# A change to a kernel

A Trainium2 kernel in Tile for eight cores. Each change is traced through the code before it is run; then its result is given, and at the end why.

## The inputs

From the reference program:

~~~python
D_MODEL = 2048
BATCH = 1
SEQ = 512
DEPTH = 2
GRID_W = 64
CTX_LEN = 256
HEAD_DIM = 128
Q_BLOCK = 128
ROPE_BASE = 10000.0
EPS = 1e-6
NEG_INF = -1e30
A_HEADS = 8
A_QK_DIM = 64
A_V_DIM = 128
B_HEADS = 8
B_KV_HEADS = 2
WINDOW = 128
NBAND = (WINDOW + Q_BLOCK - 1) // Q_BLOCK
PAD = NBAND * Q_BLOCK
BAND = (2 * NBAND + 1) * Q_BLOCK
C_HEADS = 8
C_KV_HEADS = 2
D_HEADS = 8
D_Q_RANK = 512
D_KV_RANK = 256
D_NOPE = 128
D_ROPE = 64
D_V = 128
A_Q = A_HEADS * 2 * A_QK_DIM
A_K = A_HEADS * 2 * A_QK_DIM
A_V = A_HEADS * A_V_DIM
A_IN = A_Q + A_K + A_V
B_Q = B_HEADS * HEAD_DIM
B_K = B_KV_HEADS * HEAD_DIM
B_V = B_KV_HEADS * HEAD_DIM
B_IN = B_Q + B_K + B_V
C_Q = C_HEADS * HEAD_DIM
C_K = C_KV_HEADS * HEAD_DIM
C_V = C_KV_HEADS * HEAD_DIM
C_IN = C_Q + C_K + C_V
D_IN = D_Q_RANK + D_KV_RANK + D_ROPE
MIX_WIDTH = A_HEADS * A_V_DIM + B_HEADS * HEAD_DIM
EVEN_IN = A_IN + B_IN + MIX_WIDTH
ODD_IN = C_IN + D_IN + MIX_WIDTH
N_EVEN = (DEPTH + 1) // 2
N_ODD = DEPTH // 2
def setup_float32(seed: int = 0) -> dict:
    key = jax.random.key(0)
    ks = jax.random.split(key, 23)
    n = lambda k, shape, s: jax.random.normal(k, shape, jnp.float32) * s
    gain = lambda k, shape: 1.0 + 0.02 * jax.random.normal(k, shape, jnp.float32)
    return {
        "x": n(ks[0], (BATCH, SEQ, D_MODEL), 1.0),
        "c": n(ks[1], (BATCH, D_MODEL), 1.0),
        "ctx": n(ks[2], (BATCH, CTX_LEN, D_MODEL), 1.0),
        "c_ctx": n(ks[3], (D_MODEL,), 1.0),
        "w_mod": n(ks[4], (DEPTH, D_MODEL, 3 * D_MODEL), 0.5 * D_MODEL ** -0.5),
        "b_mod": n(ks[5], (DEPTH, 3 * D_MODEL), 0.01),
        "norm_g": gain(ks[6], (DEPTH, D_MODEL)),
        "w_o": n(ks[7], (DEPTH, MIX_WIDTH, D_MODEL), MIX_WIDTH ** -0.5),
        "final_g": gain(ks[8], (D_MODEL,)),
        "e_w_in": n(ks[9], (N_EVEN, D_MODEL, EVEN_IN), D_MODEL ** -0.5),
        "a_lam_q1": n(ks[10], (N_EVEN, A_QK_DIM), 0.1),
        "a_lam_k1": n(ks[11], (N_EVEN, A_QK_DIM), 0.1),
        "a_lam_q2": n(ks[12], (N_EVEN, A_QK_DIM), 0.1),
        "a_lam_k2": n(ks[13], (N_EVEN, A_QK_DIM), 0.1),
        "a_sub_g": gain(ks[14], (N_EVEN, A_V_DIM)),
        "b_sink": n(ks[15], (N_EVEN, B_HEADS), 1.0),
        "o_w_in": n(ks[16], (N_ODD, D_MODEL, ODD_IN), D_MODEL ** -0.5),
        "c_q_g": gain(ks[17], (N_ODD, HEAD_DIM)),
        "c_k_g": gain(ks[18], (N_ODD, HEAD_DIM)),
        "d_q_a_g": gain(ks[19], (N_ODD, D_Q_RANK)),
        "d_kv_a_g": gain(ks[20], (N_ODD, D_KV_RANK)),
        "d_w_q_b": n(ks[21], (N_ODD, D_Q_RANK, D_HEADS * (D_NOPE + D_ROPE)), D_Q_RANK ** -0.5),
        "d_w_kv_b": n(ks[22], (N_ODD, D_KV_RANK, D_HEADS * (D_NOPE + D_V)), D_KV_RANK ** -0.5),
    }
def setup_float32(seed=0):
    import zlib
    import numpy as np
    out = dict(_drawn_inputs(seed))
    spreads = {}
    factors = {'b_mod': 8.0,
     'norm_g': 8.0,
     'final_g': 23.87,
     'a_lam_q1': 8.0,
     'a_lam_k1': 3.508,
     'a_lam_q2': 200.0,
     'a_lam_k2': 3.92,
     'a_sub_g': 8.0,
     'b_sink': 8.0,
     'c_q_g': 8.0,
     'c_k_g': 8.0,
     'd_q_a_g': 8.0,
     'd_kv_a_g': 8.0,
     'd_w_q_b': 5.155}
    for name, (base, spread) in spreads.items():
        noise = np.random.default_rng([zlib.crc32(name.encode()), seed]).standard_normal(out[name].shape)
        drawn = base * np.exp(spread * noise) if base else spread * noise
        out[name] = __import__('jax').numpy.asarray(drawn.astype(out[name].dtype))
    for name, factor in factors.items():
        out[name] = (out[name] * factor).astype(out[name].dtype)
    return out
def setup_inputs():
    return {k: jnp.asarray(v).astype(jnp.bfloat16) for k, v in setup_float32(0).items()}
~~~

## The kernel

This version passes the check below. Parts that the changes do not touch are left out, as marked.

~~~python
import math
import ml_dtypes
import numpy as np
import concourse.tile as tile
from concourse import bass, mybir
F32 = mybir.dt.float32
BF = mybir.dt.bfloat16
HF = mybir.dt.float16
ACT = mybir.ActivationFunctionType
ALU = mybir.AluOpType
AX = mybir.AxisListType
EPS = 1e-6
GROUPS = [list(range(8))]
MASKED = -1e30
def input_shard_spec():
    cores = ("core_a", "core_b", "hbm")
    return {
        "x": (None, None, cores),
        "ctx": (None, None, cores),
        "w_o": (None, None, cores),
        "norm_g": (None, cores),
        "final_g": (cores,),
    }
def _bc(a, d, n):
    shape = list(a.shape)
    shape[d] = n
    return a.broadcast_to(shape)
def _angles(dim):
    rows = 512 // 64
    row = np.repeat(np.arange(rows), 64).astype(np.float32)
    col = np.tile(np.arange(64), rows).astype(np.float32)
    n = dim // 4
    inv = (np.float32(10000.0) ** (-np.arange(n, dtype=np.float32) / np.float32(n))).astype(np.float32)
    ang = np.concatenate([row[:, None] * inv[None], col[:, None] * inv[None]], axis=-1)
    return np.cos(ang).astype(np.float32), np.sin(ang).astype(np.float32)
# ... lines 36 to 56 left out
def kernel(tc, ins, outs):
# ... lines 58 to 66 left out
    ident_d = nc.inline_tensor(np.eye(128, dtype=np.float32).astype(bf), "ident")
# ... lines 68 to 77 left out
    with ExitStack() as es:
# ... lines 79 to 90 left out
        def order(*engines):
            manual.clear()
            manual.update(engines)
            region[0].__exit__(None, None, None)
            region[0] = tc.manual_schedule(engines={getattr(mybir.EngineType, e) for e in engines})
            region[0].__enter__()
        def scores():
            return psc.tile([128, 1024], F32, name="sc")
        def pj():
            return ppj.tile([128, 1024], F32, name="pj")
        def tps(dt=HF):
            return ptp.tile([128, 1024], dt, name="tps")
        def ops():
            return po.tile([128, 512], F32, name="ops")
        loads = []
        wait_load = mybir.DependencyInfo(mybir.DependencyClass.Sync, mybir.DependencyReason.DATA)
        def kslices(dst, src):
            return nc.sync.dma_start(out=dst, in_=src.rearrange("(k p) n -> p k n", p=128))
        def load_after(i, prev):
            tc.add_manual_dep(i.ins, prev.ins.name, wait_load, reason="pace")
        def paced(dst, src):
            nk, n = dst.shape[1], dst.shape[2]
            step = nk if nk * n <= 1024 else max(2, 2048 // n)
            for k in range(0, nk, step):
                e = min(nk, k + step)
                i = kslices(dst[:, k:e, :], src[128 * k:128 * e, :])
                if len(loads) > 1:
                    tc.add_manual_dep(i.ins, loads[-2].ins.name, wait_load, reason="pace")
                loads.append(i)
        class Filler:
            def __init__(self):
                self.gens = []
                self.post = []
                self.clock = 0.0
                self.done = 0
            def add(self, *gens):
                self.gens.extend(gens)
            def later(self, us, fn):
                self.post.append([self.clock + us, fn])
            def spend(self, us):
                self.clock += us
                for p in list(self.post):
                    if p[0] <= self.clock:
                        self.post.remove(p)
                        p[1]()
            def step(self):
                try:
                    self.spend(next(self.gens[0]))
                except StopIteration:
                    self.gens.pop(0)
                    self.done += 1
            def run(self, us):
                end = self.clock + us
                while self.clock < end and self.gens:
                    self.step()
                self.spend(max(0.0, end - self.clock))
            def until(self, n):
                while self.done < n:
                    self.step()
            def drain(self):
                while self.gens:
                    self.step()
                while self.post:
                    self.spend(0.5)
        cvec = cp.tile([128, 2, 16], BF, name="cvec")
        nc.scalar.dma_start(out=cvec[:, 0, :], in_=ins["c"][0].rearrange("(p k) -> p k", k=16))
        nc.scalar.dma_start(out=cvec[:, 1, :], in_=ins["c_ctx"][:].rearrange("(p k) -> p k", k=16))
        identb = cp.tile([128, 128], BF, name="identb")
        nc.scalar.dma_start(out=identb[:], in_=ident_d[:])
        vrow = ap.tile([106, 128], BF, name="kvs")
# ... lines 161 to 164 left out
        def load_wm(name, parts):
            t = wp.tile([128, 16, len(parts), 256], BF, name=name)
            for i, (l, sec) in enumerate(parts):
                nc.sync.dma_start(
                    out=t[:, :, i, :],
                    in_=ins["w_mod"][l][:, bass.ds(psp * 256 + 2048 * sec, 256)].rearrange("(p k) n -> p k n", k=16))
            return t
        xnat = ap.tile([128, 6, 256], BF, name="xnat")
# ... lines 173 to 176 left out
        W0a = wp.tile([128, 16, 4, 128], BF, name="t4")
        def load_a(s):
            return kslices(W0a[:, :, s, :], w0[:, bass.ds(psp * 128 + 1024 * s, 128)])
        load_a(2)
        ident = cp.tile([128, 128], HF, name="ident")
        nc.vector.tensor_copy(ident[:], identb[:])
        identf = cp.tile([128, 128], F32, name="identf")
        nc.vector.tensor_copy(identf[:], identb[:])
        onesb = cp.tile([128, 1], HF, name="onesb")
        nc.vector.memset(onesb[:], 1.0)
        onesf = cp.tile([128, 128], F32, name="onesf")
        nc.vector.memset(onesf[:], 1.0)
        mhalf = cp.tile([128, 8], F32, name="mhalf")
        nc.vector.memset(mhalf[:], -0.5)
        def rsqrt(dst, src):
            n = src.shape[1]
            nc.gpsimd.tensor_tensor(out=dst, in0=src, in1=mhalf[0:src.shape[0], 0:n], op=ALU.pow)
        def block(outs_, n, stream=None):
            return tc.collective(replica_groups=GROUPS, shared_outs=outs_, sems=n, stream=stream)
        def bcast(cc, i, dst, src, pat="R p f -> S p R f"):
            inc = cc.remote_dma_broadcast_einops(dst, src, remote_sem=cc.sems[i], repeat=pat)
            cc.wait_inc(cc.sems[i], inc, acquire=[dst])
        def allgather(dst, src, stream=None):
            with block([dst], 1, stream) as cc:
                bcast(cc, 0, dst, src)
        cth = cp.tile([128, 2, 16], F32, name="cth")
# ... lines 203 to 205 left out
        cs = cp.tile([128, 16, 2, 2], HF, name="cs")
# ... lines 207 to 209 left out
        vT = cp.tile([128, 106], F32, name="vT")
        bm = cp.tile([128, 6, 2], F32, name="bm")
        def load_vT():
            t_ = tps(BF)
            nc.tensor.transpose(t_[:, 0:106], vrow[:], identb[0:106, 0:106])
            nc.vector.tensor_copy(vT[:], t_[:, 0:106])
            nc.vector.tensor_copy(bm[:], vT[:, 0:96].rearrange("p (a j) -> p a j", j=16)[:, :, bass.ds(pdve * 2, 2)])
        modT = cp.tile([128, 12, 2], F32, name="modT")
        def mod_mm(ps, c0, wm, i, t):
            for k in range(16):
                nc.tensor.matmul(ps[:, c0:c0 + 4], lhsT=wm[:, k, i, 128 * t:128 * t + 128],
                                 rhs=cs[:, k].rearrange("p h v -> p (h v)"), start=(k == 0), stop=(k == 15))
        def mod_fin(ps, c0, j):
            m = sp.tile([128, 4], F32, name="mod_s")
            nc.vector.tensor_copy(m[:], ps[:, c0:c0 + 4])
            nc.vector.scalar_tensor_tensor(out=modT[:, j, :], in0=m[:, 0:2], scalar=bm[:, (j // 6) * 3 + j % 3, (j // 3) % 2:(j // 3) % 2 + 1], in1=m[:, 2:4],
                                           op0=ALU.add, op1=ALU.add)
        acol = cp.tile([128, 2, 2, 2], F32, name="acol")
        def mod_cols(l, t):
            nc.vector.tensor_scalar(acol[:, l, t, :], modT[:, l * 6 + t * 3 + 1, :], 1.0,
                                    vT[:, 96 + 2 * l + t:97 + 2 * l + t], op0=ALU.add, op1=ALU.mult)
        xT = ap.tile([128, 2, 768], F32, name="xT")
        sq = ap.tile([128, 2, 768], HF, name="sq")
# ... lines 233 to 238 left out
        def stats_send(cc, i, got, n, first=0):
            ps = scores()
            for d0 in range(0, n, 512):
                d1 = min(n, d0 + 512)
                for t in range(2):
                    nc.tensor.matmul(ps[0:1, d0:d1], lhsT=onesb[:], rhs=sq[:, t, first + d0:first + d1], start=(t == 0),
                                     stop=(t == 1))
            row = tp.tile([1, 768], F32, name="gth", bufs=1)
            nc.scalar.copy(row[:, 0:n], ps[0:1, 0:n])
            bcast(cc, i, got[:, 0:n], row[:, 0:n], "R v f -> S (R v) f")
        def stats_got():
            return tp.tile([8, 768], F32, name="rowg", bufs=1)
        def stats_rstd(got, n):
            ps = ops()
            for j in range(n // 128):
                nc.tensor.matmul(ps[:, j:j + 1], lhsT=got[:, 128 * j:128 * j + 128], rhs=onesf[0:8, 0:1],
                                 start=True, stop=True)
            m = sp.tile([128, 8], F32, name="rs_m")
            nc.vector.tensor_scalar(m[:, 0:n // 128], ps[:, 0:n // 128], 256.0 / 2048, EPS, op0=ALU.mult, op1=ALU.add)
            r = sp.tile([128, 8], F32, name="rs_r")
            rsqrt(r[:, 0:n // 128], m[:, 0:n // 128])
            return r
        rb = ap.tile([128, 768], F32, name="rb")
        oc = cp.tile([98, 96], F32, name="oc")
        lh2 = cp.tile([98, 96], F32, name="lh2")
        def rstd_diag(got, n):
            r = stats_rstd(got, n)
            dg = tp.tile([128, 6, 128], F32, name="u")
            nb = n // 128
            nc.vector.tensor_tensor(out=dg[:, 0:nb], in0=_bc(identf[:].unsqueeze(1), 1, nb),
                                    in1=_bc(r[:, 0:nb].unsqueeze(2), 2, 128), op=ALU.mult)
            return dg
        def rstd_bcast(dg, n):
            ps = pj()
            for j in range(n // 128):
                nc.tensor.matmul(ps[:, 128 * j:128 * j + 128], lhsT=onesf[:], rhs=dg[:, j, :], start=True, stop=True)
            nc.scalar.copy(rb[:, 0:n], ps[:, 0:n])
        def own_lh2(dst, got):
            gown = tp.tile([8, 96], F32, name="gown", bufs=1)
            nc.vector.tensor_copy(gown[:, 0:64], got[:, bass.ds(pdve * 64, 64)])
            nc.vector.tensor_copy(gown[:, 64:96], got[:, bass.ds(pdve * 32 + 512, 32)])
            ps = ops()
            nc.tensor.matmul(ps[0:96, 0:1], lhsT=gown[:], rhs=onesf[0:8, 0:1], start=True, stop=True)
            m = sp.tile([98, 1], F32, name="own_m")
            nc.vector.tensor_scalar(m[0:96, :], ps[0:96, 0:1], 256.0 / 2048, EPS, op0=ALU.mult, op1=ALU.add)
            ro = sp.tile([98, 1], F32, name="own_r")
            nc.gpsimd.memset(ro[96:98, :], 1.0)
            rsqrt(ro[0:96, :], m[0:96, :])
            return nc.vector.tensor_scalar(dst, oc[:], ro[:], None, op0=ALU.mult)
        def new_hs(name):
            return ap.tile([128, 2, 770], HF, name=name)
        def put_h(hs, l, t, shift):
            h_last[0] = nc.vector.tensor_scalar(hs[:, t, 0:512], xT[:, t, 0:512], acol[:, l, t, 0:1], None, op0=ALU.mult)
            nc.scalar.activation(hs[:, t, 512:768], xT[:, t, 512:768], ACT.Copy, scale=acol[:, l, t, 1:2])
            shift()
            nc.gpsimd.tensor_copy(hs[:, t, 768:770], modT[:, l * 6 + t * 3, :])
        h_last = [None]
        def put_lo(lo, hs, l, t):
            for v, (a, b) in enumerate([(0, 512), (512, 768)]):
                nc.vector.scalar_tensor_tensor(out=lo[:, t, a:b], in0=xT[:, t, a:b], scalar=acol[:, l, t, v:v + 1],
                                               in1=hs[:, t, a:b], op0=ALU.mult, op1=ALU.subtract)
            nc.gpsimd.tensor_tensor(out=lo[:, t, 768:770], in0=modT[:, l * 6 + t * 3, :], in1=hs[:, t, 768:770],
                                    op=ALU.subtract)
# ... lines 302 to 305 left out
        hgs = [ap.tile([128, 8, 770], HF, name="big%d" % t) for t in range(2)]
        hlo = wp.tile([128, 2, 8, 770], HF, name="lo")
# ... lines 308 to 323 left out
        HI = [hgs[0][:], hgs[1][:]]
        LO = [hlo[:, 0], hlo[:, 1]]
        perm = cp.tile([128, 2, 128], F32, name="perm")
        nc.sync.dma_start(out=perm[:], in_=perm_d[:].rearrange("p (t n) -> p t n", t=2))
        townt = cp.tile([96, 192], F32, name="townt")
        nc.sync.dma_start(out=townt[:], in_=own_d[bass.ds(psp * 96, 96), :])
        nc.sync.dma_start(out=oc[:], in_=oc_d[:])
        lamv = cp.tile([128, 4, 64], BF, name="lamv")
        for i, nm in enumerate(["a_lam_q1", "a_lam_k1", "a_lam_q2", "a_lam_k2"]):
            nc.sync.dma_start(out=lamv[:, i, :], in_=_bc(ins[nm][0:1, :], 0, 128))
        sinkb = cp.tile([128, 1], BF, name="sinkb")
        nc.sync.dma_start(out=sinkb[:], in_=_bc(ins["b_sink"][0:1, bass.ds(psp, 1)], 0, 128))
        subg = cp.tile([128, 1], BF, name="subg")
        nc.sync.dma_start(out=subg[:], in_=ins["a_sub_g"][0].rearrange("(p o) -> p o", o=1))
        mask = cp.tile([128, 256], BF, name="mask")
        nc.sync.dma_start(out=mask[:], in_=mask_d[:])
        gqb = cp.tile([128, 1], BF, name="gqb")
        nc.sync.dma_start(out=gqb[:], in_=ins["c_q_g"][0].rearrange("(p o) -> p o", o=1))
        gk = cp.tile([96, 128], BF, name="gk")
        nc.sync.dma_start(out=gk[:], in_=_bc(ins["c_k_g"][0:1, :], 0, 96))
        fg = cp.tile([128, 256], BF, name="fg")
        nc.sync.dma_start(out=fg[:], in_=_bc(ins["final_g"][:].rearrange("(o n) -> o n", o=1), 0, 128))
        load_after(load_a(0), h_last[0])
        tabT = cp.tile([128, 4, 512], F32, name="tabT")
# ... lines 348 to 350 left out
        later = [(0, 2), (1, 2), (1, 0), (1, 1)]
        wml = [load_wm("t1", [later[0]])]
        W0g = wp.tile([128, 16, 2, 128], BF, name="t6")
# ... lines 354 to 357 left out
        W0v = wp.tile([128, 16, 256], BF, name="wo0")
        kslices(W0v[:], w0[:, 4352:4608])
        W0k = wp.tile([128, 16, 256], BF, name="t1")
# ... lines 361 to 363 left out
        def rope(dst, src, cos, sin, g, h):
            p = src.shape[0]
            ta = tp.tile([128, 256], F32, name="ropea", bufs=1)
            tb = tp.tile([128, 256], F32, name="ropeb", bufs=1)
            va = ta[0:p, 0:g * 2 * h].rearrange("p (g t f) -> p g t f", g=g, t=2)
            vb = tb[0:p, 0:g * 2 * h].rearrange("p (g t f) -> p g t f", g=g, t=2)
            nc.vector.tensor_tensor(out=va, in0=src,
                                    in1=_bc(_bc(cos.unsqueeze(1).unsqueeze(1), 1, g), 2, 2), op=ALU.mult)
            sb = _bc(sin.unsqueeze(1), 1, g)
            nc.vector.scalar_tensor_tensor(out=vb[:, :, 0, :], in0=src[:, :, 1, :], scalar=-1.0, in1=sb,
                                           op0=ALU.mult, op1=ALU.mult)
            nc.vector.tensor_tensor(out=vb[:, :, 1, :], in0=src[:, :, 0, :], in1=sb, op=ALU.mult)
            nc.gpsimd.tensor_tensor(out=dst, in0=va, in1=vb, op=ALU.add)
        def rope_mm(src, kind, p=128, ps=None, lhsT=None):
            ps = ops() if ps is None else ps
            nc.tensor.matmul(ps[0:p, :], lhsT=perm[0:p, kind, 0:p] if lhsT is None else lhsT, rhs=src, start=True, stop=True)
            return ps
        def ropeT(dst, src, ps, kind, p=128, scale=1.0, gain=None):
            qc = tp.tile([128, 512], F32, name="rqc", bufs=1)
            qs = tp.tile([128, 512], F32, name="rqs", bufs=1)
            nc.vector.scalar_tensor_tensor(out=qc[0:p, :], in0=src, scalar=scale if gain is None else gain,
                                           in1=tabT[0:p, 2 * kind, :],
                                           op0=ALU.mult, op1=ALU.mult)
            nc.vector.scalar_tensor_tensor(out=qs[0:p, :], in0=ps[0:p, :], scalar=scale, in1=tabT[0:p, 2 * kind + 1, :],
                                           op0=ALU.mult, op1=ALU.mult)
            nc.gpsimd.tensor_tensor(out=dst, in0=qc[0:p, :], in1=qs[0:p, :], op=ALU.add)
        def project(s, parts, W, n):
            last = len(parts) - 1
            for i, h in enumerate(parts):
                for R in range(8):
                    a, z, k = (i == 0 and R == 0), (i == last and R == 7), 2 * R + i % 2
                    nc.tensor.matmul(s[:, 0:512], lhsT=W(k), rhs=h[:, R, 0:512], start=a, stop=z)
                    if n > 512:
                        nc.tensor.matmul(s[:, 512:n + 2], lhsT=W(k), rhs=h[:, R, 512:n + 2], start=a, stop=z)
                    else:
                        nc.tensor.matmul(s[:, 512:514], lhsT=W(k), rhs=h[:, R, 512:514], start=a, stop=z)
                    yield 0.4 if n > 512 else 0.28
        def denorm(s, n):
            bcols = sp.tile([128, 2], F32, name="bc")
            nc.vector.tensor_copy(bcols[:], s[:, n:n + 2])
            u = tp.tile([128, 768], F32, name="u")
            nc.vector.tensor_tensor(out=u[:, 0:n], in0=s[:, 0:n], in1=rb[:, 0:n], op=ALU.mult)
            nc.scalar.activation(u[:, 0:512], u[:, 0:512], ACT.Identity, bias=bcols[:, 0:1])
            if n > 512:
                nc.vector.tensor_scalar(u[:, 512:n], u[:, 512:n], bcols[:, 1:2], None, op0=ALU.add)
            return u
        fill = Filler()
        qkT = ap.tile([128, 3, 2, 768], HF, name="qkT")
        vA = ap.tile([128, 6, 128], HF, name="vA")
        gT = ap.tile([128, 2, 768], HF, name="gT")
        SB = 128 ** -0.5
        def gen_v():
            s = scores()
            yield from project(s, HI, lambda k: W0a[:, k, 2, :], 768)
            u = denorm(s, 768)
            raw = tp.tile([128, 768], HF, name="raw", bufs=1)
            nc.scalar.copy(raw[:], u[:])
            def post():
                t_ = tps()
                for j in range(6):
                    nc.tensor.transpose(t_[:, 128 * j:128 * j + 128], raw[:, 128 * j:128 * j + 128], ident[:])
                nc.scalar.copy(vA[:], t_[:, 0:768].rearrange("p (j n) -> p j n", n=128))
            fill.later(3.2, post)
        def gen_qk(pool, w, slot, kind, scale):
            s = pool()
            yield from project(s, HI + LO, lambda k: W0a[:, k, w, :], 768)
            u = denorm(s, 768)
            def post():
                ropeT(u[:, 0:512], u[:, 0:512], rope_mm(u[:, 0:512], kind), kind, scale=scale)
                nc.gpsimd.tensor_scalar(u[:, 512:768], u[:, 512:768], scale, None, op0=ALU.mult)
                nc.scalar.copy(qkT[:, slot, 0, :], u[:])
                nc.vector.tensor_tensor(out=qkT[:, slot, 1, :], in0=u[:], in1=qkT[:, slot, 0, :], op=ALU.subtract)
            fill.later(2.6, post)
        def gen_gate(W, h, hg, n, pool=pj):
            s = pool()
            yield from project(s, hg, lambda k: W[:, k, h, :], n)
            u = denorm(s, n)
            th = tp.tile([128, 768], HF, name="gth", bufs=1)
            nc.scalar.activation(th[:, 0:n], u[:, 0:n], ACT.Tanh, scale=0.5)
            nc.vector.scalar_tensor_tensor(out=gT[:, h, 0:n], in0=th[:, 0:n], scalar=1.0, in1=u[:, 0:n],
                                           op0=ALU.add, op1=ALU.mult)
        after = mybir.DependencyInfo(mybir.DependencyClass.NoSync, mybir.DependencyReason.DATA)
        def hold(i, prev, engine):
            if prev is not None and engine not in manual:
                tc.add_manual_dep(i.ins, prev.ins.name, after, reason="order")
        def own_slices(parts, name, prev=None):
            o = ap.tile([128, 2, 8, 98], HF, name=name)
            for t in range(2):
                for d, w, src in ((0, 64, bass.ds(pdve * 64, 64)), (64, 32, bass.ds(pdve * 32 + 512, 32)),
                                  (96, 2, slice(768, 770))):
                    i = nc.vector.tensor_copy(o[:, t, :, d:d + w], parts[t][:, :, src])
                    hold(i, prev, "DVE")
            return o
        kvg_t = []
        def gen_mod(i):
            l, sec = later[i]
            ps = ops()
            for t in range(2):
                mod_mm(ps, 4 * t, wml[i], 0, t)
            for t in range(2):
                mod_fin(ps, 4 * t, l * 6 + t * 3 + sec)
            if i == 3:
                for t in range(2):
                    mod_cols(1, t)
            yield 1.2
        def gen_own0():
# ... lines 470 to 485 left out
            ssb = tp.tile([128, 512], F32, name="rqc", bufs=1)
            nc.scalar.copy(ssb[0:98, :], s[0:98, 0:512])
            def post():
                ps = ops()
                nc.tensor.matmul(ps[0:96, :], lhsT=lh2[:], rhs=ssb[0:98, :], start=True, stop=True)
                kf = tp.tile([96, 256], F32, name="ckn", bufs=1)
                rope(kf[:].rearrange("p (g t f) -> p g t f", g=2, t=2),
                     ps[0:96, 0:256].rearrange("p (g t f) -> p g t f", g=2, t=2),
                     townt[:, 64:128], townt[:, 128:192], 2, 64)
                kvn = tp.tile([96, 768], HF, name="nat", bufs=1)
                nc.scalar.copy(kvn[:, 512:768], ps[0:96, 256:512])
                nc.scalar.copy(kvn[:, 0:256], kf[:])
                nc.vector.tensor_tensor(out=kvn[:, 256:512], in0=kf[:], in1=kvn[:, 0:256], op=ALU.subtract)
                def post2():
                    t_ = tps()
                    for j in range(6):
                        nc.tensor.transpose(t_[:, 96 * j:96 * j + 96], kvn[:, 128 * j:128 * j + 128], ident[0:96, 0:96])
                    kvs = ap.tile([128, 576], HF, name="kvs")
                    nc.scalar.copy(kvs[:], t_[:, 0:576])
                    kvg = ap.tile([128, 8, 576], HF, name="kvg")
                    kvg_t.append(kvg)
                    allgather(kvg[:], kvs[:], "kv")
                fill.later(5.5, post2)
            fill.later(1.0, post)
        ysrc = ap.tile([128, 2, 768], HF, name="hs")
        def softmax(s_view, n, sinkcol=None, scale=1.0):
            nm = sp.tile([128, 1], F32, name="nm")
# ... lines 513 to 518 left out
            P = tp.tile([128, 768], HF, name="P", bufs=3)
            sm = sp.tile([128, 1], F32, name="sm")
# ... lines 521 to 524 left out
            if sinkcol is not None:
                es_ = sp.tile([128, 1], F32, name="es_")
# ... lines 527 to 529 left out
        flip = [0]
        def evac(dst, src):
            flip[0] ^= 1
            if flip[0]:
                nc.vector.tensor_copy(dst, src)
            else:
                nc.scalar.copy(dst, src)
        def put_y(ti, h, src, scal):
            return nc.vector.scalar_tensor_tensor(out=ysrc[:, h, 128 * ti:128 * ti + 128], in0=src, scalar=scal,
                                           in1=gT[:, h, 128 * ti:128 * ti + 128], op0=ALU.mult, op1=ALU.mult)
        def A_scores(ti):
# ... lines 541 to 551 left out
            def finish():
                (P1, s1), (P2, s2) = Ps
                r1 = sp.tile([128, 1], F32, name="r1")
                nc.vector.reciprocal(r1[:], s1[:])
                nc.vector.tensor_scalar(P1[:, 0:n], P1[:, 0:n], r1[:], kap[:, 1:2], op0=ALU.mult, op1=ALU.mult)
                r2 = sp.tile([128, 1], F32, name="r2")
                nc.vector.reciprocal(r2[:], s2[:])
                nc.vector.tensor_scalar(r2[:], r2[:], kap[:, 2:3], None, op0=ALU.mult)
                nc.vector.scalar_tensor_tensor(out=P1[:, 0:n], in0=P2[:, 0:n], scalar=r2[:], in1=P1[:, 0:n],
                                               op0=ALU.mult, op1=ALU.add)
                return P1, n
            return finish
        def p_transposes(P, n, kp, t_=None):
            nk = n // kp
            t_ = t_ or tps()
            PT = tp.tile([128, 1024], HF, name="PT")
            for j0, j1 in ((0, min(4, nk)), (4, nk)):
                if j0 < j1:
                    for j in range(j0, j1):
                        nc.tensor.transpose(t_[0:kp, 128 * j:128 * j + 128], P[:, kp * j:kp * j + kp], ident[:])
                    evac(PT[0:kp, 128 * j0:128 * j1], t_[0:kp, 128 * j0:128 * j1])
            return PT, nk
        def A_values(ti, PT, nk):
            kt0 = 0 if ti < 4 else 4
            o = ops()
            for j in range(nk):
                nc.tensor.matmul(o[:, 0:128], lhsT=PT[:, 128 * j:128 * j + 128], rhs=vA[:, kt0 + j, :],
                                 start=(j == 0), stop=(j == nk - 1))
            junk = tp.tile([128, 128], HF, name="junk")
            ss = sp.tile([128, 1], F32, name="ss")
            nc.scalar.activation(junk[:], o[:, 0:128], ACT.Square, scale=0.0625, accum_out=ss[:])
            e = sp.tile([128, 1], F32, name="e")
            nc.vector.tensor_scalar(e[:], ss[:], 256.0 / 128, kap[:, 3:4], op0=ALU.mult, op1=ALU.add)
            rs = sp.tile([128, 1], F32, name="rs")
            rsqrt(rs[:], e[:])
            y = tp.tile([128, 128], HF, name="y")
            nc.vector.tensor_scalar(y[:], o[:, 0:128], rs[:], None, op0=ALU.mult)
            return y
        def A_out(ti, y):
            t2 = tps()
            nc.tensor.transpose(t2[:, 0:128], y[:], ident[:])
            return put_y(ti, 0, t2[:, 0:128], sg[:])
        v_last = [None]
        def v_out(o, PT, nk, kp, vparts):
            for j in range(nk):
                v_last[0] = nc.tensor.matmul(o, lhsT=vparts[j], rhs=PT[0:kp, 128 * j:128 * j + 128],
                                             start=(j == 0), stop=(j == nk - 1))
            return o
        head = pdve // 4
        kTB = ap.tile([128, 768], HF, name="kTB")
        kTBl = ap.tile([128, 768], HF, name="kTBl")
        vB = ap.tile([128, 6, 128], HF, name="vB")
        def B_keys():
            kvg0 = kvg_t[0][:]
            vTB = ap.tile([128, 768], HF, name="vTB")
            for dst, j0 in ((kTB, 0), (kTBl, 2), (vTB, 4)):
                for a, b, n, d in ((0, 512, 64, 0), (512, 768, 32, 64)):
                    nc.vector.tensor_copy(dst[:, a:b].rearrange("p (r n) -> p r n", n=n),
                                          kvg0[:, :, bass.ds(head * 96 + 96 * j0 + d, n)])
            t_ = tps()
            for j in range(6):
                nc.tensor.transpose(t_[:, 128 * j:128 * j + 128], vTB[:, 128 * j:128 * j + 128], ident[:])
            nc.scalar.copy(vB[:], t_[:, 0:768].rearrange("p (j n) -> p j n", n=128))
# ... lines 615 to 622 left out
        lamp = cp.tile([128, 2, 64], F32, name="lamp")
        lams = cp.tile([128, 2], F32, name="lams")
# ... lines 625 to 628 left out
        lame = cp.tile([128, 2], F32, name="lame")
        nc.scalar.activation(lame[:], lams[:], ACT.Exp)
        nlam = cp.tile([128, 1], F32, name="nlam")
        nc.vector.tensor_tensor(out=nlam[:], in0=lame[:, 1:2], in1=lame[:, 0:1], op=ALU.subtract)
        nc.vector.tensor_scalar(nlam[:], nlam[:], -0.2, None, op0=ALU.add)
        sink = cp.tile([128, 2], F32, name="sink")
        hold(nc.vector.tensor_copy(sink[:, 0:1], sinkb[:]), lh2_0, "DVE")
        hold(nc.vector.tensor_scalar(sink[:, 1:2], sinkb[:], -1.0, None, op0=ALU.mult), lh2_0, "DVE")
        kap = cp.tile([128, 4], F32, name="kap")
# ... lines 638 to 642 left out
        gqc = cp.tile([128, 1], F32, name="gqc")
        hold(nc.vector.tensor_copy(gqc[:], gqb[:]), lh2_0, "DVE")
        permg = cp.tile([128, 128], F32, name="permg")
        nc.gpsimd.tensor_scalar(permg[:], perm[:, 1, :], gqc[:], None, op0=ALU.mult)
        sg = cp.tile([128, 1], F32, name="sg")
# ... lines 648 to 653 left out
        for i, ti in enumerate(seq):
# ... lines 655 to 668 left out
        ygs = [ap.tile([128, 8, 768], HF, name="big%d" % h) for h in range(2)]
        yb = ygs[1][:].rearrange("p r n -> p (r n)").rearrange("p (c r n) -> p c r n", c=2, r=8)
        yblock = block([ygs[0][:], ygs[1][:]], 3)
        cc = yblock.__enter__()
        bcast(cc, 0, ygs[0][:], ysrc[:, 0, :])
        w1 = ins["o_w_in"][0]
        W1b = wp.tile([128, 16, 384], BF, name="t4")
        W1x = wp.tile([128, 16, 832], BF, name="lo")
# ... lines 677 to 680 left out
        wo0 = wp.tile([128, 16, 256], BF, name="wo0")
        paced(wo0[:], ins["w_o"][0])
        W1ck = wp.tile([128, 16, 256], BF, name="t1")
        paced(W1ck[:], w1[:, 1024:1280])
        def normalise(P, sm, n):
            def finish():
                r = sp.tile([128, 1], F32, name="rB")
                nc.vector.reciprocal(r[:], sm[:])
                nc.vector.tensor_scalar(P[:, 0:n], P[:, 0:n], r[:], None, op0=ALU.mult)
                return P, n
            return finish
# ... lines 692 to 714 left out
        def gen_half0(t, pool):
            so.append(pool())
            for R in range(8):
                for c in range(2):
                    hold(nc.tensor.matmul(so[t][:, 512 * c:512 * c + 384], lhsT=wo0[:, R, 128 * t:128 * t + 128],
                                          rhs=ygs[0][:, R, 384 * c:384 * c + 384], start=(R == 0), stop=False),
                         v_last[0], "PE")
                yield 0.4
        P = {0: B_scores(0), 1: B_scores(1)}
# ... lines 724 to 726 left out
        for ti in range(6):
# ... lines 728 to 743 left out
        W1g = wp.tile([128, 16, 2, 128], BF, name="t6")
        for s in range(2):
            paced(W1g[:, :, s, :], w1[:, bass.ds(psp * 128 + 2368 + 1024 * s, 128)])
        wqb = wp.tile([128, 4, 192], BF, name="wqb")
        paced(wqb[:], ins["d_w_q_b"][0][:, bass.ds(psp * 192, 192)])
        wkvb = wp.tile([128, 2, 256], BF, name="wkvb")
# ... lines 750 to 756 left out
        def half1(c):
            for t in range(2):
                for R in range(8):
                    nc.tensor.matmul(so[t][:, 512 * c:512 * c + 384], lhsT=wo0[:, 8 + R, 128 * t:128 * t + 128],
                                     rhs=yb[:, c, R, :], start=False, stop=(R == 7))
        hs = ap.tile([128, 2, 514], HF, name="kvgc")
        oslot = ap.tile([128, 8, 2, 98], HF, name="hown")
        hown = ap.tile([128, 8, 2, 98], HF, name="hown2")
        got1 = stats_got()
        HI = [ap.tile([128, 8, 514], HF, name="big%d" % t) for t in range(2)]
        with block([hown[:], got1[:], HI[0][:], HI[1][:]], 4, "h") as cc:
# ... lines 768 to 786 left out
            inc = cc.remote_dma_broadcast_einops(hown[:].rearrange("p r t n -> p r (t n)"),
                                                 oslot[:].rearrange("p s t n -> p s (t n)"),
                                                 remote_sem=cc.sems[0], rearrange="R p s f -> s p R f")
            cc.wait_inc(cc.sems[0], inc, acquire=[hown[:]])
            for t in range(2):
                nc.scalar.activation(sq[:, t, :], xT[:, t, :], ACT.Square, scale=0.0625)
# ... lines 793 to 797 left out
        HI = [h[:] for h in HI]
# ... lines 799 to 801 left out
        def own_mm(part, ts):
            ps, a, b, W = own_parts[part]
            for t in ts:
                for R in range(8):
                    nc.tensor.matmul(ps[0:98, a:b], lhsT=hown[:, R, t, :], rhs=W(2 * R + t),
                                     start=(t == R == 0), stop=(t == 1 and R == 7))
        lh2h = cp.tile([98, 96], HF, name="lh2h")
        ssb = tp.tile([98, 1344], HF, name="u")
# ... lines 810 to 816 left out
        nat = tp.tile([96, 1344], HF, name="nat", bufs=1)
        jk = tp.tile([96, 512], HF, name="gth", bufs=1)
        ckn = tp.tile([96, 256], F32, name="ckn", bufs=1)
        kvs1 = ap.tile([128, 384], HF, name="kvs")
        kvg1 = ap.tile([128, 8, 384], HF, name="kvgc")
        kvg = ap.tile([128, 8, 544], HF, name="kvg")
        nc.tensor.matmul(sB[0:96, 0:512], lhsT=lh2h[:], rhs=ssb[:, 0:512], start=True, stop=True)
        st = sp.tile([96, 2], F32, name="stk")
# ... lines 825 to 828 left out
        rst = sp.tile([96, 2], F32, name="rstk")
# ... lines 830 to 841 left out
        st = sp.tile([96, 2], F32, name="stk")
# ... lines 843 to 845 left out
        rst = sp.tile([96, 2], F32, name="rstk")
        rsqrt(rst[:], st[:])
        rope(nat[:, 1280:1344].rearrange("p (g t f) -> p g t f", g=1, t=2),
             pk[0:96, 256:320].rearrange("p (g t f) -> p g t f", g=1, t=2), townt[:, 0:32], townt[:, 32:64], 1, 32)
        nc.scalar.activation(nat[:, 0:512], pq[0:96, :], ACT.Copy, scale=rst[:, 0:1])
        nc.vector.tensor_scalar(nat[:, 512:768], pk[0:96, 0:256], rst[:, 1:2], None, op0=ALU.mult)
        def gen_cq():
            s = pj()
            yield from project(s, HI, lambda k: W1b[:, k, 0:128], 512)
            bcols = sp.tile([128, 2], F32, name="bc")
            nc.vector.tensor_copy(bcols[:], s[:, 512:514])
            u = tp.tile([128, 768], F32, name="u")
            nc.vector.tensor_tensor(out=u[:, 0:512], in0=s[:, 0:512], in1=rb[:, 0:512], op=ALU.mult)
            nc.vector.tensor_scalar(u[:, 0:512], u[:, 0:512], bcols[:, 0:1], None, op0=ALU.add)
            qsq = tp.tile([128, 512], HF, name="gth", bufs=1)
            nc.scalar.activation(qsq[:], u[:, 0:512], ACT.Square, scale=0.0625)
            def post():
                pst = ops()
                for ti in range(4):
                    nc.tensor.matmul(pst[:, ti:ti + 1], lhsT=qsq[:, 128 * ti:128 * ti + 128], rhs=onesb[:],
                                     start=True, stop=True)
                stq = sp.tile([128, 4], F32, name="stq")
                nc.vector.tensor_scalar(stq[:], pst[:, 0:4], 256.0, 128 * EPS, op0=ALU.mult, op1=ALU.add)
                ropeT(qTC, u[:, 0:512], rope_mm(u[:, 0:512], 1, lhsT=permg[:]), 1, gain=gqc[:])
                rsqrt(rq[:], stq[:])
            fill.later(2.6, post)
        rq = cp.tile([128, 4], F32, name="rq")
        q1T = ap.tile([128, 3, 768], HF, name="qkT")
        qTC, qTD, qpT = q1T[:, 0, 0:512], q1T[:, 1, 0:512], q1T[0:64, 2, 0:512]
        gT = ap.tile([128, 2, 768], HF, name="gT")
        first_gen = fill.done
        fill.add(gen_cq(), gen_gate(W1g, 0, HI, 512), gen_gate(W1g, 1, HI, 512))
        fill.run(1.1)
        t_ = tps()
        for j in range(4):
            nc.tensor.transpose(t_[:, 96 * j:96 * j + 96], nat[:, 768 + 128 * j:896 + 128 * j], ident[0:96, 0:96])
        nc.scalar.copy(kvs1[:], t_[:, 0:384])
        lat = block([kvg1[:], kvg[:]], 2, "kv")
        cc = lat.__enter__()
        bcast(cc, 0, kvg1[:], kvs1[:])
        fill.until(first_gen + 1)
        t_ = tps()
        for j in range(4):
            nc.tensor.transpose(t_[:, 64 * j:64 * j + 64], nat[0:64, 128 * j:128 * j + 128], ident[0:64, 0:64])
        for j in range(2):
            nc.tensor.transpose(t_[:, 256 + 96 * j:352 + 96 * j], nat[:, 512 + 128 * j:640 + 128 * j],
                                ident[0:96, 0:96])
        nc.tensor.transpose(t_[0:64, 448:544], nat[:, 1280:1344], ident[0:96, 0:96])
        kvs2 = ap.tile([128, 544], HF, name="kvs2")
        nc.gpsimd.memset(kvs2[64:128, 448:544], 0.0)
# ... lines 896 to 899 left out
        ysrc1 = ap.tile([128, 2, 512], HF, name="hs")
        def put_y1(ti, h, src):
            nc.vector.scalar_tensor_tensor(
                out=ysrc1[:, h, 128 * ti:128 * ti + 128], in0=src, scalar=0.5,
                in1=gT[:, h, 128 * ti:128 * ti + 128], op0=ALU.mult, op1=ALU.mult)
        def C_scores(ti):
            s = scores()
            for d0, w in ((0, 512), (512, 256)):
                nc.tensor.matmul(s[:, d0:d0 + w], lhsT=qTC[:, 128 * ti:128 * ti + 128], rhs=kTC[:, d0:d0 + w],
                                 start=True, stop=True)
            return normalise(*softmax(s[:, 0:768], 768, scale=rq[:, ti:ti + 1]), 768)
        kTC = ap.tile([128, 768], HF, name="kTB")
        vTC = ap.tile([128, 768], HF, name="vTB")
        for dst, c0 in ((kTC, 0), (vTC, 192)):
            nc.vector.tensor_copy(dst[:].rearrange("p (r n) -> p r n", n=96), kvg1[:, :, bass.ds(head * 96 + c0, 96)])
        fill.run(2.8)
        vC = ap.tile([96, 8, 128], HF, name="vA")
        t_ = tps()
        for R in range(8):
            nc.tensor.transpose(t_[0:96, 128 * R:128 * R + 128], vTC[:, 96 * R:96 * R + 96], ident[:])
        nc.scalar.copy(vC[:], t_[0:96, :].rearrange("p (j n) -> p j n", n=128))
        fill.until(first_gen + 2)
        P = {0: C_scores(0)}
        SD = 192 ** -0.5
        kTD = ap.tile([128, 8, 96], HF, name="kTD")
        vD = ap.tile([96, 8, 128], HF, name="vB")
        def gen_D():
            s = sq_ = pj()
            for j in range(4):
                hold(nc.tensor.matmul(s[:, 0:512], lhsT=wqb[:, j, 0:128], rhs=kvg[:, :, 64 * j:64 * j + 64],
                                      start=(j == 0), stop=(j == 3)), v_last[0], "PE")
            nc.vector.tensor_copy(qTD, s[:, 0:512])
            yield 1.05
            for j in range(4):
                nc.tensor.matmul(s[0:64, 512:1024], lhsT=wqb[:, j, 128:192], rhs=kvg[:, :, 64 * j:64 * j + 64],
                                 start=(j == 0), stop=(j == 3))
            praw = tp.tile([128, 768], F32, name="u")
            nc.scalar.copy(praw[0:64, 0:512], s[0:64, 512:1024])
            yield 1.05
            ropeT(qpT, praw[0:64, 0:512], rope_mm(praw[0:64, 0:512], 0, 64, sq_[:, 0:512]), 0, 64)
            yield 0.55
            s = pj()
            for hh in range(2):
                for j in range(2):
                    nc.tensor.matmul(s[:, 512 * hh:512 * hh + 384], lhsT=wkvb[:, j, 0:128],
                                     rhs=kvg[:, 4 * hh:4 * hh + 4, 256 + 96 * j:352 + 96 * j],
                                     start=(j == 0), stop=(j == 1))
            for hh in range(2):
                evac(kTD[:, 4 * hh:4 * hh + 4, :], s[:, 512 * hh:512 * hh + 384].rearrange("p (r n) -> p r n", n=96))
            yield 0.8
            s = pj()
            for R in range(8):
                for j in range(2):
                    nc.tensor.matmul(s[0:96, 128 * R:128 * R + 128], lhsT=kvg[:, R, 256 + 96 * j:352 + 96 * j],
                                     rhs=wkvb[:, j, 128:256], start=(j == 0), stop=(j == 1))
            for hh in range(2):
                evac(vD[:, 4 * hh:4 * hh + 4, :], s[0:96, 512 * hh:512 * hh + 512].rearrange("p (r n) -> p r n", n=128))
            yield 1.1
        def D_scores(ti):
            qc = slice(128 * ti, 128 * ti + 128)
            s = scores()
            for hh in range(2):
                sl = s[:, 512 * hh:512 * hh + 384]
                nc.tensor.matmul(sl, lhsT=qTD[:, qc], rhs=kTD[:, 4 * hh:4 * hh + 4, :], start=True, stop=False)
                nc.tensor.matmul(sl, lhsT=qpT[:, qc], rhs=kvg[0:64, 4 * hh:4 * hh + 4, 448:544], start=False, stop=True)
            sv = s[:].rearrange("p (a b) -> p a b", a=2)[:, :, 0:384]
            nm = sp.tile([128, 1], F32, name="nm")
            nc.vector.tensor_reduce(out=nm[:], in_=sv, axis=AX.XY, op=ALU.max, negate=True)
            nc.vector.tensor_scalar(nm[:], nm[:], SD, None, op0=ALU.mult)
            P = tp.tile([128, 768], HF, name="P", bufs=3)
            sm = sp.tile([128, 1], F32, name="sm")
            nc.scalar.activation(P[:].rearrange("p (a b) -> p a b", a=2), sv, ACT.Exp, bias=nm[:], scale=SD,
                                 accum_out=sm[:])
            return normalise(P, sm, 768)
        wo1 = wp.tile([128, 16, 256], BF, name="wo0")
        wo1_load = kslices(wo1[:], ins["w_o"][1])
        tc.add_manual_dep(wo1_load.ins, lh2_1.ins.name, wait_load, reason="pace")
        yg1 = [ap.tile([128, 8, 512], HF, name="big%d" % h) for h in range(2)]
        yb1 = yg1[1][:].rearrange("p r n -> p (r n)").rearrange("p (c r n) -> p c r n", c=2, r=8)
        got2 = stats_got()
        gotc = tp.tile([8, 256], F32, name="gown", bufs=1)
        got2 = [got2[:, 0:256], gotc[:]]
        fin = wp.tile([128, 4, 8, 256], BF, name="lo")
        last = block([yg1[0][:], yg1[1][:], got2[0], got2[1], fin[:]], 9)
        cc = last.__enter__()
        fill.add(gen_D())
        def so1(t, c):
            return so_[:, 512 * c + 256 * t:512 * c + 256 * t + 256]
        def gen_half0_1():
            for t in range(2):
                for R in range(8):
                    for c in range(2):
                        hold(nc.tensor.matmul(so1(t, c), lhsT=wo1[:, R, 128 * t:128 * t + 128],
                                              rhs=yg1[0][:, R, 256 * c:256 * c + 256], start=(t == R == 0), stop=False),
                             v_last[0], "PE")
                    yield 0.28
        steps = [(C_scores, vC, 0, t) for t in range(4)] + [(D_scores, vD, 1, t) for t in range(4)]
        P[1] = C_scores(1)
        p = P.pop(0)()
        tC = tps()
        for i, (f, v, h, ti) in enumerate(steps):
            if i == 2:
                fill.drain()
                so_ = pj()
            PT, nk = p_transposes(*p, 96, tC)
            if i < 7:
                p = P.pop(i + 1)()
            if i < 6:
                P[i + 2] = steps[i + 2][0](steps[i + 2][3])
            fill.run(2.0 if i < 4 else 1.0)
            if ti == 0:
                oC = ops()
            o = v_out(oC[:, 128 * ti:128 * ti + 128], PT, nk, 96, [v[:, R, :] for R in range(8)])
            put_y1(ti, h, o)
            if i == 3:
                bcast(cc, 0, yg1[0][:], ysrc1[:, 0, :])
            if i == 5:
                bcast(cc, 1, yb1[:, 0], ysrc1[:, 1, 0:256])
                fill.add(gen_half0_1())
        bcast(cc, 2, yb1[:, 1], ysrc1[:, 1, 256:512])
        fill.drain()
        order("SP", "Pool")
        x2 = ap.tile([128, 2, 512], F32, name="kvg")
        ob = ap.tile([128, 4, 256], BF, name="xnat")
# ... lines 1024 to 1053 left out
~~~

## The check

Each version is built for the chip and then run in the instruction-level simulator with its race detector on. The run must end, and the outputs must be finite and agree with the reference within bounds. A version can fail by a data race, a semaphore race, a deadlock, NaN or inf, wrong values, a read of memory that it has not written, or a refusal by the build. The simulator fills memory that was never written with NaN and refuses most reads of bytes that still belong to an earlier tile. Tile gives a tile its slot at its first write; tiles of one tag take their slots in the order in which the code first writes them, while other ready work may be reordered; a deadlock over slots is found when the kernel is built.

## Change 1, to the kernel above

~~~diff
--- before.py
+++ after.py
@@ -378,7 +378,7 @@
             ps = ops() if ps is None else ps
             nc.tensor.matmul(ps[0:p, :], lhsT=perm[0:p, kind, 0:p] if lhsT is None else lhsT, rhs=src, start=True, stop=True)
             return ps
-        def ropeT(dst, src, ps, kind, p=128, scale=1.0, gain=None):
+        def ropeT(dst, src, ps, kind, p=128, scale=1.0, gain=None, add=None):
             qc = tp.tile([128, 512], F32, name="rqc", bufs=1)
             qs = tp.tile([128, 512], F32, name="rqs", bufs=1)
             nc.vector.scalar_tensor_tensor(out=qc[0:p, :], in0=src, scalar=scale if gain is None else gain,
@@ -386,7 +386,7 @@
                                            op0=ALU.mult, op1=ALU.mult)
             nc.vector.scalar_tensor_tensor(out=qs[0:p, :], in0=ps[0:p, :], scalar=scale, in1=tabT[0:p, 2 * kind + 1, :],
                                            op0=ALU.mult, op1=ALU.mult)
-            nc.gpsimd.tensor_tensor(out=dst, in0=qc[0:p, :], in1=qs[0:p, :], op=ALU.add)
+            (add or nc.gpsimd).tensor_tensor(out=dst, in0=qc[0:p, :], in1=qs[0:p, :], op=ALU.add)
         def project(s, parts, W, n):
             last = len(parts) - 1
             for i, h in enumerate(parts):
@@ -565,10 +565,10 @@
             nk = n // kp
             t_ = t_ or tps()
             PT = tp.tile([128, 1024], HF, name="PT")
+            for j in range(nk):
+                nc.tensor.transpose(t_[0:kp, 128 * j:128 * j + 128], P[:, kp * j:kp * j + kp], ident[:])
             for j0, j1 in ((0, min(4, nk)), (4, nk)):
                 if j0 < j1:
-                    for j in range(j0, j1):
-                        nc.tensor.transpose(t_[0:kp, 128 * j:128 * j + 128], P[:, kp * j:kp * j + kp], ident[:])
                     evac(PT[0:kp, 128 * j0:128 * j1], t_[0:kp, 128 * j0:128 * j1])
             return PT, nk
         def A_values(ti, PT, nk):
@@ -859,22 +859,25 @@
             nc.vector.tensor_scalar(u[:, 0:512], u[:, 0:512], bcols[:, 0:1], None, op0=ALU.add)
             qsq = tp.tile([128, 512], HF, name="gth", bufs=1)
             nc.scalar.activation(qsq[:], u[:, 0:512], ACT.Square, scale=0.0625)
+            sc_ = scores()
+            def rope_():
+                ropeT(qTC, u[:, 0:512], rope_mm(u[:, 0:512], 1, ps=sc_[:, 0:512], lhsT=permg[:]), 1, gain=gqc[:],
+                      add=nc.vector)
             def post():
-                pst = ops()
                 for ti in range(4):
-                    nc.tensor.matmul(pst[:, ti:ti + 1], lhsT=qsq[:, 128 * ti:128 * ti + 128], rhs=onesb[:],
+                    nc.tensor.matmul(sc_[:, 512 + ti:513 + ti], lhsT=qsq[:, 128 * ti:128 * ti + 128], rhs=onesb[:],
                                      start=True, stop=True)
                 stq = sp.tile([128, 4], F32, name="stq")
-                nc.vector.tensor_scalar(stq[:], pst[:, 0:4], 256.0, 128 * EPS, op0=ALU.mult, op1=ALU.add)
-                ropeT(qTC, u[:, 0:512], rope_mm(u[:, 0:512], 1, lhsT=permg[:]), 1, gain=gqc[:])
+                nc.vector.tensor_scalar(stq[:], sc_[:, 512:516], 256.0, 128 * EPS, op0=ALU.mult, op1=ALU.add)
                 rsqrt(rq[:], stq[:])
-            fill.later(2.6, post)
+            fill.later(1.4, rope_)
+            fill.later(1.41, post)
         rq = cp.tile([128, 4], F32, name="rq")
         q1T = ap.tile([128, 3, 768], HF, name="qkT")
         qTC, qTD, qpT = q1T[:, 0, 0:512], q1T[:, 1, 0:512], q1T[0:64, 2, 0:512]
         gT = ap.tile([128, 2, 768], HF, name="gT")
         first_gen = fill.done
-        fill.add(gen_cq(), gen_gate(W1g, 0, HI, 512), gen_gate(W1g, 1, HI, 512))
+        fill.add(gen_cq(), gen_gate(W1g, 0, HI, 512))
         fill.run(1.1)
         t_ = tps()
         for j in range(4):
@@ -912,13 +915,13 @@
         vTC = ap.tile([128, 768], HF, name="vTB")
         for dst, c0 in ((kTC, 0), (vTC, 192)):
             nc.vector.tensor_copy(dst[:].rearrange("p (r n) -> p r n", n=96), kvg1[:, :, bass.ds(head * 96 + c0, 96)])
-        fill.run(2.8)
+        fill.run(1.0)
         vC = ap.tile([96, 8, 128], HF, name="vA")
         t_ = tps()
         for R in range(8):
             nc.tensor.transpose(t_[0:96, 128 * R:128 * R + 128], vTC[:, 96 * R:96 * R + 96], ident[:])
         nc.scalar.copy(vC[:], t_[0:96, :].rearrange("p (j n) -> p j n", n=128))
-        fill.until(first_gen + 2)
+        fill.run(0.6)
         P = {0: C_scores(0)}
         SD = 192 ** -0.5
         kTD = ap.tile([128, 8, 96], HF, name="kTD")
@@ -974,15 +977,11 @@
         wo1 = wp.tile([128, 16, 256], BF, name="wo0")
         wo1_load = kslices(wo1[:], ins["w_o"][1])
         tc.add_manual_dep(wo1_load.ins, lh2_1.ins.name, wait_load, reason="pace")
-        yg1 = [ap.tile([128, 8, 512], HF, name="big%d" % h) for h in range(2)]
-        yb1 = yg1[1][:].rearrange("p r n -> p (r n)").rearrange("p (c r n) -> p c r n", c=2, r=8)
         got2 = stats_got()
         gotc = tp.tile([8, 256], F32, name="gown", bufs=1)
         got2 = [got2[:, 0:256], gotc[:]]
         fin = wp.tile([128, 4, 8, 256], BF, name="lo")
-        last = block([yg1[0][:], yg1[1][:], got2[0], got2[1], fin[:]], 9)
-        cc = last.__enter__()
-        fill.add(gen_D())
+        fill.add(gen_D(), gen_gate(W1g, 1, HI, 512))
         def so1(t, c):
             return so_[:, 512 * c + 256 * t:512 * c + 256 * t + 256]
         def gen_half0_1():
@@ -995,18 +994,24 @@
                     yield 0.28
         steps = [(C_scores, vC, 0, t) for t in range(4)] + [(D_scores, vD, 1, t) for t in range(4)]
         P[1] = C_scores(1)
+        fill.until(first_gen + 2)
         p = P.pop(0)()
         tC = tps()
         for i, (f, v, h, ti) in enumerate(steps):
-            if i == 2:
-                fill.drain()
+            if i == 4:
                 so_ = pj()
             PT, nk = p_transposes(*p, 96, tC)
             if i < 7:
                 p = P.pop(i + 1)()
             if i < 6:
                 P[i + 2] = steps[i + 2][0](steps[i + 2][3])
-            fill.run(2.0 if i < 4 else 1.0)
+            if i == 3:
+                fill.drain()
+                yg1 = [ap.tile([128, 8, 512], HF, name="big%d" % h) for h in range(2)]
+                yb1 = yg1[1][:].rearrange("p r n -> p (r n)").rearrange("p (c r n) -> p c r n", c=2, r=8)
+                last = block([yg1[0][:], yg1[1][:], got2[0], got2[1], fin[:]], 9)
+                cc = last.__enter__()
+            fill.run((2.1, 2.5, 2.8, 0.0)[i] if i < 4 else 1.0)
             if ti == 0:
                 oC = ops()
             o = v_out(oC[:, 128 * ti:128 * ti + 128], PT, nk, 96, [v[:, R, :] for R in range(8)])
~~~

### Trace

1. Hunks in order.
 - `ropeT` gains `add=None`; the final add runs on `(add or nc.gpsimd)`.
 - `p_transposes` issues all `nk` transposes into `t_` (one 2 KiB bank) before either `evac`.
 - `gen_cq` replaces two `ops()` tiles with one `scores()` tile `sc_` (two banks); `post` splits into `rope_` at +1.4 and `post` at +1.41.
 - gate 1 leaves the first `fill.add`.
 - `fill.run(2.8)` becomes 1.0, and `fill.until(first_gen + 2)` becomes `fill.run(0.6)`.
 - `yg1` (tags big0, big1), `yb1` and the `last` block move into the loop at i == 3; `fill.add` takes gen_D, then gate 1.
 - `fill.until(first_gen + 2)` comes after `P[1]`; `so_ = pj()` moves to i == 4; the drain moves to i == 3; the run lengths change.

2. `ropeT` on VectorE. The operands are `qc` and `qs`, F32 in SBUF at partition 0, and the output is `qTC`, HF in SBUF. That is legal for VectorE, and both inputs start in the same quadrant. Other callers pass no `add` and keep GpSimd. The read of `qs` straight after its write on the same engine needs a semaphore; it is a tracked dependency between tiles, and Tile emits all semaphores.

3. `p_transposes`, last layer: kp = 96, n = 768, nk = 8. Eight transposes write columns 0..1023 of `tC[0:96]`; then `evac(PT[0:96, 0:512])` and `evac(PT[0:96, 512:1024])`. Layer 0 uses kp = 128: nk = 6 gives 0..4 and 4..6, and nk = 2 gives 0..2 with the second pair skipped since 4 < 2 is false. Every evacuated column is written first. The transposes' output is 2-byte at unit step with even runs, so each element lands in place.

4. Do the two evacuations now collide? `flip` alternates VectorE and ScalarE, and both read one bank in the same quadrants with no PE work between. The Trainium skill (PSUM) states that two engines reading one bank × quadrant at once raise PSUM_COLLISION, reads against reads included. `tC` is one tensor, however, and Tile serializes any same-bank pair of two engines within a tensor. The next trip's transposes write `tC` again and wait for both readers. The pair is ordered.

5. `sc_` layout. `rope_mm(..., ps=sc_[:, 0:512], lhsT=permg[:])` fills bank 0 of the tile. The four matmuls go to `sc_[:, 512 + ti:513 + ti]`, bank 1, each with start and stop. Each start clears written bits over bank 1 but keeps data (Trainium skill, PSUM), and no group there accumulates further. `sc_[:, 512:516]` is exactly what was written. `rope_mm` slices `ps[0:p, :]`, which works on a view, as `sq_[:, 0:512]` already shows.

6. Is `qTC`/`rq` written before `C_scores(0)`? Take the clock as 0 when gen_cq ends in `fill.until(first_gen + 1)`. Gate 0 steps cost 0.28 each. `fill.run(1.0)`: four steps, clock 1.12. `fill.run(0.6)`: end 1.72; step 5 reaches 1.40, step 6 reaches 1.68, step 7 reaches 1.96. If rounding makes step 5 miss 1.4, step 6 fires both posts. So `rope_` and `post` are traced, in that order, before `C_scores(0)` reads `qTC` and `rq[:, 0:1]`.

7. Single-slot tags around this. `qsq` holds tag `gth` with bufs=1; gate 0's `th` is written only after its 16 steps, and 7 are done, so `qsq`'s reader in `post` comes first. `u` of gen_cq is read by `rope_` before gate 0 writes its own `u`. `rqc`/`rqs` are next written in gen_D. Between the `scores()` call and the first write of `sc_` no other scores tile is written; its readers come before `C_scores(0)`. The buffer count of that pool is not printed, but even one slot gives no cycle.

8. Is gen_D finished before `D_scores(0)`? That call is `steps[4]`, traced at i = 2, and the drain now sits at i = 3, after it. Only the runs of i = 0 and i = 1 can cover it.
 - After `fill.until(first_gen + 2)` gate 0 is done and the queue is [gen_D, gate 1].
 - gen_D costs 1.05, 1.05, 0.55, 0.8, 1.1, in all 4.55.
 - i = 0, `run(2.1)`: two steps reach 2.10. A rounding shortfall only adds the third.
 - i = 1, `run(2.5)`: end 4.60; steps to 2.65, 3.45, 4.55; since 4.55 < 4.60 the generator is popped and gate 1 does one step, to 4.83. With the third step already taken, the end is 5.15 and gen_D still completes.

 All of `qTD`, `qpT`, `kTD` and `vD` are written before their yields, hence before i = 2. The margin is 0.05, but even without popping, the fifth step starts at 3.45, well inside.

9. Gate 1: one step at i = 1, ten at i = 2 (`run(2.8)`), the rest in the drain at i = 3. `gT[:, 1]` is first read by `put_y1` with h = 1 at i = 4, after the drain. `gT[:, 0]` is read at i = 0, after gate 0 closed. The `HI` argument is bound at `fill.add`, still the layer's views, and `W1g` is not reallocated in between.

10. PSUM `pj` tiles: gate 0, three in gen_D, gate 1, then `so_` at i = 4, first written by `gen_half0_1` added at i = 5. Each earlier one is fully read before the next is first written. Could `oC` block anything? It holds an `ops` slot from i = 0 to 3, and gen_D and gate 1 call no `ops()`; the two former `ops()` uses in gen_cq are gone. Nothing waits behind it.

11. Collective move. `cc` from `last.__enter__()` is set at i = 3 before `bcast(cc, 0, yg1[0][:], ...)` in the same trip; bcasts at i = 5 and after use it too. Between `lat` and i = 3 the loop does not use `cc`. `yg1` reuses the slots of `HI`, whose last readers (gate 1) are now all traced before the block opens. The peers' readiness then waits only for earlier work, so no cycle across cores appears. `yg1` and `so_` are looked up by `so1` and `gen_half0_1` only after assignment. Where `lat` exits lies in left-out lines, unaltered.

12. `fill.run(0.0)` at i = 3 finds no generators and spends 0. In gen_D, `hold(..., v_last[0], "PE")` now names a layer-0 matmul if reached at i = 0: an earlier instruction, so any edge it adds would point backwards. `kvg` is needed earlier on PE, but its sends precede and depend on none of this work. PE waits and proceeds.

13. Weighing. No fault was found. The riskiest new access is `D_scores(0)` at i = 2 reading `kTD` and `qpT` without the former drain; `(2.1, 2.5, 2.8, 0.0)[i]` against gen_D's yields closes it. Next is the pair of same-bank evacuations, ordered by Tile's bank tracking. Pool depths and the manual-order engines are not printed, which leaves some doubt over slots. The forecast is that the version passes.

Verdict before the run: it passes the check (chance of passing: 86 in 100).

### Result

The version passed the check.

## Why change 1 passed

A near version deadlocked:

~~~text
concourse.bass_interp.DeadlockException: Deadlock detected!
Tile big0_2018 (needed by I-2023, InstRemoteDMABroadcastHostgenTriggerAnt from kernel.py::987) is waiting for a slot of tag 'big0' (without tag= or offset=, a tile's tag is its name) of pool 'act' (bufs=1); all of that tag's slots are held by big0_1683.
Tile big1_2019 (needed by I-2023, InstRemoteDMABroadcastHostgenTriggerAnt from kernel.py::987) is waiting for a slot of tag 'big1' (without tag= or offset=, a tile's tag is its name) of pool 'act' (bufs=1); all of that tag's slots are held by big1_1684.
If the tiles on a line above must be live at the same time, raise bufs= for their tag or give some of them another tag.
[cut]
~~~

From that version to this one:

~~~diff
--- before.py
+++ after.py
@@ -978,12 +978,8 @@
         wo1_load = kslices(wo1[:], ins["w_o"][1])
         tc.add_manual_dep(wo1_load.ins, lh2_1.ins.name, wait_load, reason="pace")
-        yg1 = [ap.tile([128, 8, 512], HF, name="big%d" % h) for h in range(2)]
-        yb1 = yg1[1][:].rearrange("p r n -> p (r n)").rearrange("p (c r n) -> p c r n", c=2, r=8)
         got2 = stats_got()
         gotc = tp.tile([8, 256], F32, name="gown", bufs=1)
         got2 = [got2[:, 0:256], gotc[:]]
         fin = wp.tile([128, 4, 8, 256], BF, name="lo")
-        last = block([yg1[0][:], yg1[1][:], got2[0], got2[1], fin[:]], 9)
-        cc = last.__enter__()
         fill.add(gen_D(), gen_gate(W1g, 1, HI, 512))
         def so1(t, c):
@@ -1004,5 +1000,4 @@
         for i, (f, v, h, ti) in enumerate(steps):
             if i == 4:
-                fill.drain()
                 so_ = pj()
             PT, nk = p_transposes(*p, 96, tC)
@@ -1011,5 +1006,11 @@
             if i < 6:
                 P[i + 2] = steps[i + 2][0](steps[i + 2][3])
-            fill.run((2.1, 2.2, 2.3, 2.0)[i] if i < 4 else 1.0)
+            if i == 3:
+                fill.drain()
+                yg1 = [ap.tile([128, 8, 512], HF, name="big%d" % h) for h in range(2)]
+                yb1 = yg1[1][:].rearrange("p r n -> p (r n)").rearrange("p (c r n) -> p c r n", c=2, r=8)
+                last = block([yg1[0][:], yg1[1][:], got2[0], got2[1], fin[:]], 9)
+                cc = last.__enter__()
+            fill.run((2.1, 2.5, 2.8, 0.0)[i] if i < 4 else 1.0)
             if ti == 0:
                 oC = ops()
~~~

The most fragile point is the slot handover on tags `big0` and `big1`. The pool `act` has one buffer per tag. Layer 1's `HI` tiles hold both slots, and `gen_gate(W1g, 1, HI, 512)`, now run late from the filler, still reads them. The new `yg1` tiles need the same slots.

The message shows when they are needed. Counting from the near version's first hunk header, kernel.py::987 is `cc = last.__enter__()`. So opening the block already issues a trigger, `I-2023`, that needs `big0_2018` and `big1_2019`, long before the first `bcast`. There, gate 1 was only added to the filler after that line, so `big0_1683` and `big1_1684` (the `HI` tiles) still had readers to come. Those readers likely queued behind work waiting on the trigger, for instance the Pool add in `ropeT`; the printed part of the message does not name that link.

In this version `fill.drain()` stands directly before the `yg1` allocation and `last.__enter__()`, so gate 1's last matmul is written first and the slots can be released. The original kernel also opened the block before gate 1's first step, since `fill.until(first_gen + 2)` ends with gate 0, and it passed. So readers after the block entry are not a deadlock by themselves; they must also wait on something that the trigger holds up. In the original, gate 1 stood ahead of gen_D in the filler, so its matmuls were written before gen_D's Pool add and before `D_scores(0)`, which reads that add's `qpT`. In the near version gate 1's last matmuls come after both. That this order is what let the original pass is inferred from the code; no run shown isolates it.

On a chip. No chip run of this version is shown, and a pass in the simulator leaves that open.

The trace in hindsight. The forecast was right. Step 11 decided it: `yg1` takes the slots of `HI`, and gate 1 is traced in full before the block opens. Its conclusion does not hang on the exact count in step 9: 16 steps, nominally one at i = 1, ten at i = 2 and five in `fill.drain()`, where rounding of the clock can move a step or two but the drain always takes the rest. Step 13 ranked `D_scores(0)` as riskier; the near run shows the slot handover was the sharper edge. The pass settles the doubt over pool depths for the build and simulator. Step 3's `nk` values for layer 0 rested partly on left-out lines, and step 7's "even one slot gives no cycle" was not run.

To carry over. When filler work that reads a bufs=1 tile is moved later, check it against the entry of the collective block whose buffers take over that tag, not against the first broadcast, and look for Pool work ahead of the last reader.
